# Split-precision attention value product with re-laid scratch memory, and an earlier start of the input transposes

A Trainium2 kernel in raw Bass, reviewed for correctness before it was run.

## The reference

~~~python
import jax, jax.numpy as jnp
from jax import lax
import numpy as np
D_MODEL = 2048
BATCH = 1
SEQ = 512
DEPTH = 1
PLE_DIM = 256
ATTN_HEADS = 8
HEAD_DIM = 128
ATTN_WIDTH = ATTN_HEADS * HEAD_DIM
MOBA_BLOCK = 256
MOBA_TOPK = 3
QUERY_CHUNK = 16
LRU_WIDTH = 1024
LRU_BLOCKS = 8
LRU_BLOCK_DIM = LRU_WIDTH // LRU_BLOCKS
CONV_WIDTH = 4
LRU_C = 8.0
EPS = 1e-6
NEG = -1e30
IN_SPLITS = (ATTN_WIDTH, ATTN_WIDTH, ATTN_WIDTH, ATTN_WIDTH, LRU_WIDTH, LRU_WIDTH, D_MODEL, D_MODEL)
D_IN = sum(IN_SPLITS)
kernel_name = "moba_rglru_gated_hybrid"
def rms_norm(x, g):
    xf = x.astype(jnp.float32)
    y = xf * lax.rsqrt(jnp.mean(xf * xf, axis=-1, keepdims=True) + EPS)
    return (y * g.astype(jnp.float32)).astype(x.dtype)
def moba_attention(q, k, v):
    B, S, H, Dh = q.shape
    nblk = -(-S // MOBA_BLOCK)
    S_pad = nblk * MOBA_BLOCK
    pad = ((0, 0), (0, S_pad - S), (0, 0), (0, 0))
    q, k, v = [jnp.pad(t, pad).transpose(0, 2, 1, 3) for t in (q, k, v)]
    kb = k.reshape(B, H, nblk, MOBA_BLOCK, Dh)
    vb = v.reshape(B, H, nblk, MOBA_BLOCK, Dh)
    k_mean = jnp.mean(kb.astype(jnp.float32), axis=3)
    gate = jnp.einsum('bhsd,bhnd->bhsn', q.astype(jnp.float32), k_mean)
    qblk = jnp.arange(S_pad) // MOBA_BLOCK
    past = jnp.arange(nblk)[None, :] < qblk[:, None]
    gate = jnp.where(past, gate, NEG)
    n_sel = min(MOBA_TOPK, max(nblk - 1, 1))
    _, sel = lax.top_k(gate, n_sel)
    sel_valid = sel < qblk[:, None]
    n_chunk = S_pad // QUERY_CHUNK
    def to_chunks(t):
        return jnp.moveaxis(t.reshape(B, H, n_chunk, QUERY_CHUNK, *t.shape[3:]), 2, 0)
    starts = jnp.arange(n_chunk, dtype=jnp.int32) * QUERY_CHUNK
    scale = Dh ** -0.5
    gather = jax.vmap(jax.vmap(lambda blocks, idx: blocks[idx]))
    def chunk_fn(args):
        qc, sc, vc, start = args
        cblk = start // MOBA_BLOCK
        k_own = lax.dynamic_index_in_dim(kb, cblk, axis=2, keepdims=False)
        v_own = lax.dynamic_index_in_dim(vb, cblk, axis=2, keepdims=False)
        k_sel = gather(kb, sc)
        v_sel = gather(vb, sc)
        s_own = jnp.einsum('bhqd,bhld->bhql', qc, k_own, preferred_element_type=jnp.float32) * scale
        qpos = start + jnp.arange(QUERY_CHUNK)
        kpos = cblk * MOBA_BLOCK + jnp.arange(MOBA_BLOCK)
        s_own = jnp.where(kpos[None, :] <= qpos[:, None], s_own, NEG)
        s_sel = jnp.einsum('bhqd,bhqkld->bhqkl', qc, k_sel, preferred_element_type=jnp.float32) * scale
        s_sel = jnp.where(vc[..., None], s_sel, NEG)
        s = jnp.concatenate([s_own, s_sel.reshape(B, H, QUERY_CHUNK, n_sel * MOBA_BLOCK)], axis=-1)
        pr = jax.nn.softmax(s, axis=-1).astype(v.dtype)
        p_own = pr[..., :MOBA_BLOCK]
        p_sel = pr[..., MOBA_BLOCK:].reshape(B, H, QUERY_CHUNK, n_sel, MOBA_BLOCK)
        return (jnp.einsum('bhql,bhld->bhqd', p_own, v_own)
                + jnp.einsum('bhqkl,bhqkld->bhqd', p_sel, v_sel))
    out = lax.map(chunk_fn, (to_chunks(q), to_chunks(sel), to_chunks(sel_valid), starts))
    out = jnp.moveaxis(out, 0, 2).reshape(B, H, S_pad, Dh)[:, :, :S]
    return out.transpose(0, 2, 1, 3)
def causal_depthwise_conv(x, w, b):
    y = lax.conv_general_dilated(x, w[:, None, :], window_strides=(1,),
                                 padding=[(CONV_WIDTH - 1, 0)],
                                 dimension_numbers=('NWC', 'WIO', 'NWC'),
                                 feature_group_count=x.shape[-1])
    return y + b
def rg_lru(x, w_r, b_r, w_i, b_i, lam):
    B, S, W = x.shape
    xb = x.reshape(B, S, LRU_BLOCKS, LRU_BLOCK_DIM)
    r = jax.nn.sigmoid(jnp.einsum('bsnd,nde->bsne', xb, w_r).reshape(B, S, W) + b_r)
    i = jax.nn.sigmoid(jnp.einsum('bsnd,nde->bsne', xb, w_i).reshape(B, S, W) + b_i)
    log_a = -LRU_C * r.astype(jnp.float32) * jax.nn.softplus(-lam.astype(jnp.float32))
    a = jnp.exp(log_a)
    mult = jnp.sqrt(-jnp.expm1(2.0 * log_a))
    u = mult * (i * x).astype(jnp.float32)
    def combine(left, right):
        a1, b1 = left
        a2, b2 = right
        return a1 * a2, a2 * b1 + b2
    _, h = lax.associative_scan(combine, (a, u), axis=1)
    return h.astype(x.dtype)
def setup_inputs(seed: int = 0) -> dict:
    key = jax.random.key(seed)
    ks = jax.random.split(key, 20)
    n = jax.random.normal
    f32 = jnp.float32
    u = jax.random.uniform(ks[11], (DEPTH, LRU_WIDTH), f32, 0.9, 0.999)
    s = u ** (1.0 / LRU_C)
    lru_lambda = jnp.log(s) - jnp.log1p(-s)
    return {
        "x": n(ks[0], (BATCH, SEQ, D_MODEL), f32),
        "p": n(ks[1], (DEPTH, BATCH, SEQ, PLE_DIM), f32),
        "norm_g": 1.0 + 0.02 * n(ks[2], (DEPTH, D_MODEL), f32),
        "w_in": n(ks[3], (DEPTH, D_MODEL, D_IN), f32) * D_MODEL ** -0.5,
        "q_norm_g": 1.0 + 0.02 * n(ks[4], (DEPTH, HEAD_DIM), f32),
        "k_norm_g": 1.0 + 0.02 * n(ks[5], (DEPTH, HEAD_DIM), f32),
        "conv_w": n(ks[6], (DEPTH, CONV_WIDTH, LRU_WIDTH), f32) * CONV_WIDTH ** -0.5,
        "conv_b": 0.01 * n(ks[7], (DEPTH, LRU_WIDTH), f32),
        "lru_wr": n(ks[8], (DEPTH, LRU_BLOCKS, LRU_BLOCK_DIM, LRU_BLOCK_DIM), f32) * LRU_BLOCK_DIM ** -0.5,
        "lru_br": 0.01 * n(ks[9], (DEPTH, LRU_WIDTH), f32),
        "lru_wi": n(ks[10], (DEPTH, LRU_BLOCKS, LRU_BLOCK_DIM, LRU_BLOCK_DIM), f32) * LRU_BLOCK_DIM ** -0.5,
        "lru_bi": 0.01 * n(ks[12], (DEPTH, LRU_WIDTH), f32),
        "lru_lambda": lru_lambda,
        "w_up_attn": n(ks[13], (DEPTH, ATTN_WIDTH, D_MODEL), f32) * ATTN_WIDTH ** -0.5,
        "w_up_lru": n(ks[14], (DEPTH, LRU_WIDTH, D_MODEL), f32) * LRU_WIDTH ** -0.5,
        "w_out": n(ks[15], (DEPTH, D_MODEL, D_MODEL), f32) * D_MODEL ** -0.5,
        "ple_norm_g": 1.0 + 0.02 * n(ks[16], (DEPTH, D_MODEL), f32),
        "w_ple_gate": n(ks[17], (DEPTH, D_MODEL, D_MODEL), f32) * D_MODEL ** -0.5,
        "b_ple_gate": 0.01 * n(ks[18], (DEPTH, D_MODEL), f32),
        "w_ple": n(ks[19], (DEPTH, PLE_DIM, D_MODEL), f32) * PLE_DIM ** -0.5,
    }
def reference(x, p, norm_g, w_in, q_norm_g, k_norm_g, conv_w, conv_b, lru_wr, lru_br,
              lru_wi, lru_bi, lru_lambda, w_up_attn, w_up_lru, w_out, ple_norm_g,
              w_ple_gate, b_ple_gate, w_ple):
    B, S, _ = x.shape
    split_points = [int(v) for v in np.cumsum(IN_SPLITS)[:-1]]
    for l in range(DEPTH):
        h = rms_norm(x, norm_g[l])
        proj = jnp.einsum('bsd,de->bse', h, w_in[l])
        q, k, v, g_attn, xr, g_lru, m_attn, m_lru = jnp.split(proj, split_points, axis=-1)
        q = rms_norm(q.reshape(B, S, ATTN_HEADS, HEAD_DIM), q_norm_g[l])
        k = rms_norm(k.reshape(B, S, ATTN_HEADS, HEAD_DIM), k_norm_g[l])
        v = v.reshape(B, S, ATTN_HEADS, HEAD_DIM)
        ya = moba_attention(q, k, v).reshape(B, S, ATTN_WIDTH) * jax.nn.silu(g_attn)
        xr = causal_depthwise_conv(xr, conv_w[l], conv_b[l])
        yb = rg_lru(xr, lru_wr[l], lru_br[l], lru_wi[l], lru_bi[l], lru_lambda[l]) * jax.nn.silu(g_lru)
        ua = jnp.einsum('bse,ed->bsd', ya, w_up_attn[l])
        ub = jnp.einsum('bse,ed->bsd', yb, w_up_lru[l])
        merged = jax.nn.sigmoid(m_attn) * ua + jax.nn.sigmoid(m_lru) * ub
        x = x + jnp.einsum('bsd,de->bse', merged, w_out[l])
        pg = jax.nn.sigmoid(jnp.einsum('bsd,de->bse', rms_norm(x, ple_norm_g[l]), w_ple_gate[l]) + b_ple_gate[l])
        x = x + jnp.einsum('bsk,kd->bsd', p[l], w_ple[l]) * pg
    return x
_drawn_inputs = setup_inputs
def setup_inputs(seed=0):
    import zlib
    import numpy as np
    out = dict(_drawn_inputs(seed))
    spreads = {}
    factors = {'norm_g': 8.0,
     'q_norm_g': 8.0,
     'k_norm_g': 8.0,
     'conv_b': 14.285,
     'lru_br': 64.0,
     'lru_bi': 64.0,
     'ple_norm_g': 64.0,
     'b_ple_gate': 64.0,
     'p': 3.145,
     'w_ple_gate': 4.711,
     'w_ple': 3.149}
    for name, (base, spread) in spreads.items():
        noise = np.random.default_rng([zlib.crc32(name.encode()), seed]).standard_normal(out[name].shape)
        drawn = base * np.exp(spread * noise) if base else spread * noise
        out[name] = __import__('jax').numpy.asarray(drawn.astype(out[name].dtype))
    for name, factor in factors.items():
        out[name] = (out[name] * factor).astype(out[name].dtype)
    return out
~~~

## The kernel before

This version passed the check below.

Parts that the change does not touch are left out, as marked.

~~~python
from contextlib import ExitStack
import concourse.bass as bass
from concourse import mybir
F32 = mybir.dt.float32
F32R = mybir.dt.float32r
BF16 = mybir.dt.bfloat16
ALU = mybir.AluOpType
ACT = mybir.ActivationFunctionType
AX_X = mybir.AxisListType.X
P = 128
SEQ = 512
TT = SEQ // P
DM = 2048
KC = DM // P
HEADS = 8
WIDTH = HEADS * P
PLE = 256
PC = PLE // P
CONV = 4
LRU_C = 8.0
EPS = 1e-6
NEG = -1e30
TINY = 2.0 ** -116
SCALE = float(P) ** -0.5
SLAB = 1024
STAGES = 4
SPLITS = 2
HALF = SLAB // P
PAIR = SLAB // SEQ
COLG = DM // SEQ
OFF_Q, OFF_K, OFF_V, OFF_GA, OFF_XR, OFF_GL = (i * WIDTH for i in range(6))
OFF_MA = 6 * WIDTH
OFF_ML = OFF_MA + DM
PARTS = (OFF_K, OFF_Q, OFF_V, OFF_XR, OFF_GA, OFF_GL)
A_SLABS = 2 * len(PARTS)
B_SLABS = 6
C_SLABS = KC // PAIR
# ... lines 38 to 41 left out
MERGED_PAIRS = (range(0, 2), range(2, 4), range(4, KC // 2))
END = D0 + COLG * C_SLABS
HROWS = 8
R_NORM = HEADS * HROWS
R_PLE = R_NORM + KC
R_QG = R_PLE + KC
R_KG = R_QG + 1
ROWS = R_KG + 1
H_CB, H_BR, H_BI, H_LAM, H_PC, H_NC = 4, 5, 6, 7, 8, 9
HCOLS = 10
ATANH = [1.0 / n for n in range(17, 1, -2)]
def layer(nc, x, p, norm_g, w_in, q_norm_g, k_norm_g, conv_w, conv_b, lru_wr, lru_br, lru_wi, lru_bi,
          lru_lambda, w_up_attn, w_up_lru, w_out, ple_norm_g, w_ple_gate, b_ple_gate, w_ple, out):
    ctx = ExitStack()
    with ctx:
        def sb(name, shape, dt=F32, stack=ctx):
            return stack.enter_context(nc.sbuf_tensor(name, shape, dt))
        def sem(name):
            return ctx.enter_context(nc.semaphore(name))
# ... lines 61 to 96 left out
        with ExitStack() as early:
            xc_hi = sb("xc_hi", [P, SEQ], F32R, early)[:, :]
        sq_junk = sb("sq_junk", [P, SEQ])
        pT_hi = sb("pT_hi", [P, PC, SEQ], F32R)
        pT_lo = sb("pT_lo", [P, PC, SEQ], F32R)
        q_hi, q_lo, k_hi, k_lo = pT_hi[:, 0, :], pT_lo[:, 0, :], pT_hi[:, 1, :], pT_lo[:, 1, :]
        y_hi = sb("y_hi", [P, 2 * HEADS, SEQ], F32R)
        y_lo = sb("y_lo", [P, 2 * HEADS, SEQ], F32R)
        x1T_hi, x1T_lo = y_hi, y_lo
        WIDE = TT * DM
        with ExitStack() as early:
            sq_hi = sb("sq_hi", [P, SEQ], F32R, early)[:, :]
            sq_lo = sb("sq_lo", [P, SEQ], F32R, early)[:, :]
        area = sb("area", [P, WIDE + 3 * SLAB])
        wide = area[:, 0:WIDE].rearrange("p (t n) -> p t n", t=TT)
        merged = area[:, 0:WIDE].rearrange("p (f n) -> p f n", f=KC)
        extra = area[:, WIDE:WIDE + 3 * SLAB]
        junk = extra[:, 0:DM]
        gate_a, gate_l, term_a, term_l = (extra[:, i * SEQ:(i + 1) * SEQ] for i in range(4))
        x1_new = extra[:, 0:TT * SEQ].rearrange("p (t n) -> p t n", t=TT)
        gated = x1_new
        p_raw = extra[:, TT * SEQ:TT * SEQ + TT * PLE].rearrange("p (t n) -> p t n", t=TT)
        taken = [0]
        def cut(n):
            taken[0] += n
            assert taken[0] <= WIDE + 3 * SLAB
            return area[:, taken[0] - n:taken[0]]
        sqT, sq_raw, kT, qT, vT, v_rows = (cut(SEQ) for _ in range(6))
        k_rms = vT
        y_new = qT
        probs = [cut((t + 1) * P) for t in range(TT)]
        probsT = cut(TT * SEQ).rearrange("p (j n) -> p j n", j=TT)
        xr_pad = cut(SEQ + 4)
        xc, ga_s, r_s, i_s, a_s, m_s, h_s, gl_s = (cut(SEQ) for _ in range(8))
        a2_s, u_s = r_s, i_s
        with ExitStack() as early:
            act_hi = sb("act_hi", [P, KC, SEQ], F32R, early)
            act_lo = sb("act_lo", [P, KC, SEQ], F32R, early)
        ple = sb("ple", [P, TT, DM])
        b_gate = sb("b_gate", [P, DM])
        end_pad = sb("end_pad", [P, 2 * KC * SEQ - TT * DM - DM])
        bank = [ctx.enter_context(nc.psum_tensor(f"bank{i}", [P, SEQ], F32)) for i in range(8)]
        x_banks = bank[2:6]
# ... lines 140 to 149 left out
        zero_ready = sem("zero_ready")
        par_loaded = sem("par_loaded")
        par_turned = sem("par_turned")
        cols_ready = sem("cols_ready")
        prep = sem("prep")
        consts_b = sem("consts_b")
        lam_exp = sem("lam_exp")
        head_par_ready = sem("head_par_ready")
        x_loaded = [sem(f"x_loaded{t}") for t in range(TT)]
        x_sq = sem("x_sq")
        x_root = sem("x_root")
        x_inv = sem("x_inv")
        x_scaled = sem("x_scaled")
        x_turned = sem("x_turned")
        act_hi_ready = sem("act_hi_ready")
        act_lo_ready = sem("act_lo_ready")
        evac = [sem("evac0"), sem("evac1")]
        k_squared = sem("k_squared")
        k_root = sem("k_root")
# ... lines 169 to 173 left out
        q_hi_ready = sem("q_hi_ready")
        q_split = sem("q_split")
        k_sq_step = sem("k_sq_step")
        q_squared = sem("q_squared")
        q_summed = sem("q_summed")
        q_root = sem("q_root")
        q_inv = sem("q_inv")
        q_scale_ready = sem("q_scale_ready")
        v_turned = sem("v_turned")
        v_ready = sem("v_ready")
        scores_ready = sem("scores_ready")
        max_ready = sem("max_ready")
        bias_ready = sem("bias_ready")
        exp_ready = sem("exp_ready")
        rsum_ready = sem("rsum_ready")
        probs_ready = sem("probs_ready")
        probs_turned = sem("probs_turned")
        probsT_ready = sem("probsT_ready")
        pv_ready = sem("pv_ready")
        ya_ready = sem("ya_ready")
        ya_hi = sem("ya_hi")
        pad_ready = sem("pad_ready")
        hp_ready = sem("hp_ready")
        gates_loaded = sem("gates_loaded")
        conv_step = sem("conv_step")
        wg_hi_ready = sem("wg_hi_ready")
        wg_split = sem("wg_split")
# ... lines 201 to 259 left out
        def _(sp_eng):
            def load(slot, free_at, src, chunks):
                sp_eng.wait_ge(slab_split, free_at)
                sp_eng.sem_inc(slab_asked, 1)
                sp_eng.dma_start(slab_view(stage, slot, chunks), src).then_inc(loaded[slot], 16)
            def k_rows(w, r0, n):
                return w[r0 * P:(r0 + n) * P, :].rearrange("(c p) n -> p c n", p=P)
            def load_x(t):
                sp_eng.dma_start(wide[:, t, :], x[0, t * P:(t + 1) * P, :]).then_inc(x_loaded[t], 16)
            load_x(0)
            for r, v in ((R_PLE, ple_norm_g), (R_NORM, norm_g)):
# ... lines 271 to 309 left out
            def store(t, c):
                part = bass.ds(c * SEQ - SEQ, SEQ)
                sp_eng.dma_start(out[0, t * P:(t + 1) * P, part], wide[:, t, part]).then_inc(stored, 16)
            gate_loads(0)
            with sp_eng.Fori(1, COLG) as c:
# ... lines 315 to 326 left out
        def _(pool):
# ... lines 328 to 343 left out
            with pool.Fori(0, HEADS) as h:
                pool.wait_ge(q_summed, h + 1)
                pool.wait_ge(evac[0], h * 3 + 2)
                pool.tensor_tensor(sq_raw, kT, kT, ALU.mult)
                pool.tensor_tensor(sq_hi, kT, kT, ALU.mult).then_inc(k_sq_step, 1)
                pool.wait_ge(k_sq_step, h + 1)
                pool.tensor_tensor(sq_lo, sq_raw, sq_hi.bitcast(F32), ALU.subtract).then_inc(k_squared, 1)
                pool.wait_ge(gates_loaded, h * 32 + 32)
                pool.wait_ge(gates_turned, h + 1)
# ... lines 353 to 361 left out
                pool.wait_ge(k_spread, h + 1)
                pool.tensor_tensor(sqT, qT, qT, ALU.mult).then_inc(q_squared, 1)
                q_gain = cols[:, R_QG:R_QG + 1].broadcast_to([P, SEQ])
                pool.tensor_tensor(sq_raw, qT, q_gain, ALU.mult)
                pool.tensor_tensor(q_hi, qT, q_gain, ALU.mult).then_inc(q_hi_ready, 1)
                pool.wait_ge(q_hi_ready, h + 1)
                pool.tensor_tensor(q_lo, sq_raw, q_hi.bitcast(F32), ALU.subtract).then_inc(q_split, 1)
                pool.wait_ge(k_hi_ready, h + 1)
                pool.tensor_tensor(k_lo, kT, k_hi.bitcast(F32), ALU.subtract).then_inc(k_lo_ready, 1)
                pool.wait_ge(conv_step, h * CONV + CONV)
                pool.tensor_tensor(xc_hi, xc, ones[:, :].broadcast_to([P, SEQ]), ALU.mult).then_inc(xc_hi_ready, 1)
                pool.wait_ge(xc_hi_ready, h + 1)
                pool.tensor_tensor(xc_lo[:, :], xc, xc_hi.bitcast(F32), ALU.subtract).then_inc(xc_split, 1)
            with pool.Fori(0, KC) as f:
                pool.wait_ge(tl_ready, f + 3)
                pool.tensor_tensor(merged[:, bass.ds(f, 1), :].rearrange("p a n -> p (a n)"), term_a, term_l, ALU.add)\
                    .then_inc(merged_ready, 1)
            with pool.Fori(0, COLG) as c:
                pool.wait_ge(x1_added, c * TT + TT)
                pool.tensor_copy(wide[:, :, bass.ds(c * SEQ, SEQ)], x1_new).then_inc(x1_kept, 1)
            def gate_tile(c, t):
                pool.wait_ge(sig_ready, c * TT + (t + 1))
# ... lines 384 to 386 left out
                pool.tensor_tensor(wide[:, t, bass.ds(c * SEQ, SEQ)], gated[:, t, :],
                                   wide[:, t, bass.ds(c * SEQ, SEQ)], ALU.add).then_inc(out_ready, 1)
            with pool.Fori(0, COLG - 1) as c:
                for t in range(TT):
# ... lines 391 to 394 left out
        def _(pe):
            def product(dst, a_hi, a_lo, b_hi, b_lo, first, last):
                pe.matmul(dst, a_hi, b_hi, start=first, stop=False)
                pe.matmul(dst, a_hi, b_lo, start=False, stop=False)
                return pe.matmul(dst, a_lo, b_hi, start=False, stop=last)
            def column_slab(dst, slot, x_hi, x_lo, k0, first, last):
                for c in range(HALF):
                    mm = product(dst, slab_view(w_hi, slot, HALF)[:, c, :], slab_view(w_lo, slot, HALF)[:, c, :],
                                 x_hi[:, k0 + c, :], x_lo[:, k0 + c, :], first and c == 0, last and c == HALF - 1)
                mm.then_inc(slab_used, 1)
            def row_slab(dsts, slot, x_hi, x_lo, k0, first, last, free=None, done=None):
                for t in range(TT):
                    tok = slice(t * P, (t + 1) * P)
                    if free is not None:
                        free(t)
                    for c in range(PAIR):
                        mm = product(dsts[t][:, :], x_hi[:, k0 + c, tok], x_lo[:, k0 + c, tok],
                                     slab_view(w_hi, slot, PAIR)[:, c, :], slab_view(w_lo, slot, PAIR)[:, c, :],
                                     first and c == 0, last and c == PAIR - 1)
                    if done is not None and t < TT - 1:
                        mm.then_inc(done, 1)
                mm.then_inc(slab_used, 1)
            pe.wait_ge(const_ready, 1)
            def turn_x(c, t):
                return pe.transpose(x_banks[c % 4][:, t * P:(t + 1) * P], wide[:, t, c * P:(c + 1) * P], ident[:, :])
            for t in range(TT):
                pe.wait_ge(x_scaled, t + 1)
                for c in range(4):
                    mm = turn_x(c, t)
                    if t == TT - 1:
                        mm.then_inc(x_turned, 1)
                if t == 1:
                    pe.wait_ge(par_loaded, 16 * 9)
                    pe.transpose(bank[7][:, 0:ROWS], rows[0:ROWS, :], ident[0:ROWS, 0:ROWS]).then_inc(par_turned, 1)
            for c in range(KC):
                pe.wait_ge(act_lo_ready, c + 1)
                if c + 4 < KC:
                    for t in range(TT):
                        mm = turn_x(c + 4, t)
                    mm.then_inc(x_turned, 1)
                slot = c // HALF
                if c % HALF == 0:
                    pe.wait_ge(slab_split, slot + 1 + STAGES)
                mm = product(main[0][:, :], slab_view(w_hi, slot, HALF)[:, c % HALF, :],
                             slab_view(w_lo, slot, HALF)[:, c % HALF, :], act_hi[:, c, :], act_lo[:, c, :],
                             c == 0, c == KC - 1)
                if c % HALF == HALF - 1:
                    mm.then_inc(slab_used, 1)
            def head(h, s0):
                for s in range(s0, A_SLABS):
# ... lines 445 to 449 left out
                    if s == 2:
                        pe.wait_ge(k_squared, h + 1)
                        pe.matmul(kb_i[:, :], ones_r[:, :], sq_hi, start=True, stop=False)
                        pe.matmul(kb_i[:, :], ones_r[:, :], sq_lo, start=False, stop=True).then_inc(k_spread, 1)
                    if s == 4:
                        pe.wait_ge(q_squared, h + 1)
                        for t in range(TT):
                            mm = pe.matmul(turn[0][:, t:t + 1], sqT[:, t * P:(t + 1) * P], ones[:, 0:1],
                                           start=True, stop=True)
                        mm.then_inc(q_summed, 1)
                    if s in (5, 7):
                        if s == 5:
                            pe.wait_ge(q_split, h + 1)
                            pe.wait_ge(k_lo_ready, h + 1)
                        else:
                            pe.wait_ge(probs_ready, h * TT + 2)
                            for t in range(2):
                                for b in range(t + 1):
                                    mm = pe.transpose(turn[0][:, (t + b) * P:(t + b + 1) * P],
                                                      probs[t][:, b * P:(b + 1) * P], ident[:, :])
                            mm.then_inc(probs_turned, 1)
                        for t in range(2):
                            q0 = (s - 5 + t) * P
# ... lines 473 to 476 left out
                    if s == 6:
                        pe.wait_ge(evac[0], h * 3 + 3)
                        for t in range(TT):
                            mm = pe.transpose(turn[1][:, t * P:(t + 1) * P], vT[:, t * P:(t + 1) * P], ident[:, :])
                        mm.then_inc(v_turned, 1)
                    if s == 9:
                        pe.wait_ge(wg_split, h + 2)
# ... lines 484 to 487 left out
                        pe.wait_ge(probs_ready, h * TT + TT)
                        pe.wait_ge(probsT_ready, h * TT + 2)
                        pe.wait_ge(v_ready, h + 1)
                        for t in range(2, TT):
                            for b in range(t + 1):
                                mm = pe.transpose(turn[t - 2][:, b * P:(b + 1) * P],
                                                  probs[t][:, b * P:(b + 1) * P], ident[:, :])
                        mm.then_inc(probs_turned, 1)
                    if s == 10:
                        pe.wait_ge(i_ready, h + 1)
                        pe.wait_ge(probsT_ready, h * TT + TT)
                        for b in range(TT):
                            mm = pe.matmul(pv_r[:, b * P:SEQ], v_rows[:, b * P:(b + 1) * P], probsT[:, b, b * P:SEQ],
                                           start=(b == 0), stop=(b == TT - 1))
                        mm.then_inc(pv_ready, 1)
            pe.wait_ge(consts_b, 1)
            head(0, 2)
            with pe.Fori(1, HEADS) as h:
                head(h, 0)
            pe.wait_ge(ya_ready, HEADS)
            with pe.Fori(0, KC // 2) as j:
                for u in range(2):
                    for s in range(B_SLABS):
# ... lines 511 to 523 left out
            def turn_x1(c, banks):
                for i in range(TT):
                    for t in range(TT):
                        mm = pe.transpose(banks[i][:, t * P:(t + 1) * P], x1_new[:, t, i * P:(i + 1) * P], ident[:, :])
                    mm.then_inc(x1_turned, 1)
            def turn_p():
                pe.wait_ge(p_loaded, 16)
                for c in range(PC):
                    for t in range(TT):
                        mm = pe.transpose(bank[4 + c][:, t * P:(t + 1) * P], p_raw[:, t, c * P:(c + 1) * P], ident[:, :])
                mm.then_inc(p_turned, 1)
            def out_group(c, first):
                for s in range(C_SLABS):
# ... lines 537 to 539 left out
                    row_slab(bank[0:4], s % SPLITS, act_hi, act_lo, s * PAIR, s == 0, s == C_SLABS - 1,
                             free=(lambda t: pe.wait_ge(x1_added, c * TT + (t + 1 - TT))) if s == 0 and not first else None,
                             done=x1_tile if s == C_SLABS - 1 else None)
                    if s == 1 and first:
# ... lines 544 to 565 left out
            with pe.Fori(0, COLG) as c:
                for s in range(C_SLABS):
                    pe.wait_ge(slab_split, c * C_SLABS + (D0 + s + 1 + STAGES))
                    row_slab(bank[0:4], s % SPLITS, x1T_hi, x1T_lo, s * PAIR, s == 0, s == C_SLABS - 1,
                             free=(lambda t: pe.wait_ge(z_ready, c * TT + (t + 1))) if s == 0 else None,
                             done=z_tile if s == C_SLABS - 1 else None)
        @block.scalar
        def _(act):
            def split_hi(slot, split, staged, free_at):
                act.wait_ge(loaded[slot], staged)
                if free_at is not None:
                    act.wait_ge(slab_used, free_at)
                act.copy(w_hi[:, split, :], stage[:, slot, :]).then_inc(hi_ready, 1)
            act.dma_start(rows[0:CONV * HEADS, :], conv_w[0].rearrange("k (h d) -> (k h) d", d=P)).then_inc(par_loaded, 16)
            for k, v in ((H_CB, conv_b), (H_BR, lru_br), (H_BI, lru_bi), (H_LAM, lru_lambda)):
                act.dma_start(rows[k * HEADS:(k + 1) * HEADS, :], v[0].rearrange("(h d) -> h d", d=P))\
                    .then_inc(par_loaded, 16)
            act.wait_ge(const_ready, 1)
            for t in range(TT):
                act.wait_ge(x_loaded[t], 16)
                if t:
                    act.wait_ge(x_sq, t)
                act.activation(junk, wide[:, t, :], ACT.Square, accum_out=x_ss[:, t:t + 1]).then_inc(x_sq, 1)
                act.wait_ge(x_sq, t + 1)
                act.activation(x_std[:, t:t + 1], x_ss[:, t:t + 1], ACT.Sqrt, scale=1.0 / DM, bias=eps[:, :])\
                    .then_inc(x_root, 1)
            split_hi(0, 0, loads_of(0), None)
            act.wait_ge(cols_ready, 1)
            for c in range(KC):
# ... lines 595 to 601 left out
            with act.Fori(0, HEADS) as h:
                for s in range(A_SLABS):
# ... lines 604 to 609 left out
                    if s == 4:
                        act.wait_ge(q_summed, h + 2)
                        act.activation(q_std[:, :], turn[0][:, 0:TT], ACT.Sqrt, scale=1.0 / P, bias=eps[:, :])\
                            .then_inc(q_root, 1)
                        act.wait_ge(k_normed, h + 1)
                        act.copy(k_hi, kT).then_inc(k_hi_ready, 1)
                    if s == 5:
                        act.wait_ge(slab_used, h * A_SLABS + 6)
                        act.copy(vT, main[0][:, :]).then_inc(evac[0], 1)
                    if s in (5, 7):
                        if s == 7:
                            act.wait_ge(probs_turned, h * 2 + 1)
                            act.copy(probsT[:, 0, 0:P], turn[0][:, 0:P]).then_inc(probsT_ready, 1)
                            act.copy(probsT[:, 0:2, P:2 * P], turn[0][:, P:3 * P].rearrange("p (b n) -> p b n", b=2))\
                                .then_inc(probsT_ready, 1)
                        act.wait_ge(bias_ready, h * 2 + (s - 3) // 2)
                        for t in range(s - 5, s - 3):
                            act.activation(probs[t], score[t % 2][:, 0:(t + 1) * P], ACT.Exp, bias=exp_bias[:, t:t + 1],
                                           scale=q_scale[:, t:t + 1], accum_out=exp_sum[:, t:t + 1]).then_inc(exp_ready, 1)
                    if s == 6:
                        act.wait_ge(v_turned, h + 1)
                        act.copy(v_rows, turn[1][:, :]).then_inc(v_ready, 1)
                    if s == 9:
                        act.wait_ge(probs_turned, h * 2 + 2)
                        for t in range(2, TT):
                            act.copy(probsT[:, 0:t + 1, t * P:(t + 1) * P],
                                     turn[t - 2][:, 0:(t + 1) * P].rearrange("p (b n) -> p b n", b=t + 1))\
                                .then_inc(probsT_ready, 1)
                        act.wait_ge(gates_turned, h + 2)
                        act.wait_ge(hp_ready, h + 1)
                        act.activation(r_s, pv_r[:, :], ACT.Sigmoid, bias=hp[:, H_BR:H_BR + 1]).then_inc(r_ready, 1)
                        act.activation(i_s, kb_i[:, :], ACT.Sigmoid, bias=hp[:, H_BI:H_BI + 1]).then_inc(i_ready, 1)
                        act.wait_ge(slab_used, h * A_SLABS + 10)
                        act.activation(ga_s, main[0][:, :], ACT.Sigmoid).then_inc(ga_sig, 1)
                        act.wait_ge(r_ready, h + 1)
                        act.activation(a_s, r_s, ACT.Exp, scale=hp[:, H_NC:H_NC + 1]).then_inc(a_ready, 1)
                        act.activation(m_s, r_s, ACT.Tanh, scale=hp[:, H_PC:H_PC + 1]).then_inc(th_ready, 1)
                    if s == 10:
                        act.wait_ge(m2_ready, h + 1)
                        act.activation(m_s, m_s, ACT.Sqrt, bias=tiny[:, :]).then_inc(m_ready, 1)
                        act.wait_ge(ya_ready, h + 1)
                        act.copy(y_hi[:, bass.ds(h, 1), :].rearrange("p a n -> p (a n)"), y_new).then_inc(ya_hi, 1)
                    if s == 11:
                        act.wait_ge(slab_used, h * A_SLABS + 12)
                        act.activation(gl_s, main[1][:, :], ACT.Sigmoid).then_inc(gl_sig, 1)
                        act.wait_ge(yb_ready, h + 1)
                        act.copy(y_hi[:, bass.ds(h + HEADS, 1), :].rearrange("p a n -> p (a n)"), y_new).then_inc(yb_hi, 1)
            def split_merged_hi(pairs):
                for i in pairs:
                    act.wait_ge(merged_ready, 2 * i + 3)
                    act.copy(act_hi[:, 2 * i:2 * i + 2, :], merged[:, 2 * i:2 * i + 2, :]).then_inc(mg_hi, 1)
            def pair(j, last):
                for u in range(2):
# ... lines 663 to 687 left out
            def turned_hi(c, banks):
                for i in range(TT):
                    act.wait_ge(x1_turned, c * TT + (i + 1 - TT))
                    act.copy(gain[:, i:i + 1], cols[:, bass.ds(c * TT + (R_PLE - TT + i), 1)]).then_inc(gain_ready, 1)
                    act.wait_ge(gain_ready, c * TT + (i + 1 - TT))
                    act.activation(x1T_hi[:, bass.ds(c * TT + (i - TT), 1), :].rearrange("p a n -> p (a n)"),
                                   banks[i][:, :], ACT.Identity, scale=gain[:, i:i + 1]).then_inc(x1T_hi_ready, 1)
            def out_slots(c, first):
                for s in range(C_SLABS):
# ... lines 697 to 699 left out
                    if s == 0 and first:
                        act.wait_ge(mg_lo, KC // 2)
                        for t in range(TT):
                            act.dma_start(wide[:, t, :], x[0, t * P:(t + 1) * P, :]).then_inc(x_back, 16)
                    if s == 1 and first:
                        act.wait_ge(p_turned, 1)
                        for i in range(PC):
                            act.copy(pT_hi[:, i, :], bank[4 + i][:, :]).then_inc(p_hi, 1)
                    if s == 1 and not first:
                        turned_hi(c, bank[4:8])
# ... lines 710 to 715 left out
            for c in range(COLG):
# ... lines 717 to 719 left out
                for t in range(0, TT, 2):
                    act.copy(ple[:, t, c * SEQ:(c + 1) * SEQ], banks[t][:, :]).then_inc(ple_kept_even, 1)
                if c == 0:
                    turned_hi(COLG, bank[0:4])
# ... lines 724 to 739 left out
        def _(dve):
# ... lines 741 to 756 left out
            dve.sem_inc(tl_ready, 2)
            dve.sem_inc(merged_ready, 1)
            dve.sem_inc(x1T_lo_ready, 1)
            lam = cols[:, H_LAM * HEADS:(H_LAM + 1) * HEADS]
            neg, mag, z, den, s_, s2 = (sp[:, i, :] for i in range(6))
            for t in range(TT):
                dve.wait_ge(x_root, t + 1)
                dve.reciprocal(x_rstd[:, t:t + 1], x_std[:, t:t + 1]).then_inc(x_inv, 1)
                dve.wait_ge(x_inv, t + 1)
                dve.tensor_scalar(wide[:, t, :], wide[:, t, :], x_rstd[:, t:t + 1], None, ALU.mult).then_inc(x_scaled, 1)
                if t == 2:
                    dve.wait_ge(par_turned, 1)
                    chain(dve.tensor_copy(cols[:, :], bank[7][:, 0:ROWS]))
                    chain(dve.tensor_scalar(neg, lam, -1.0, None, ALU.mult))
                    dve.tensor_tensor(mag, lam, neg, ALU.max).then_inc(cols_ready, 1)
            split_lo(0, 0, 1)
            for c in range(KC):
                dve.wait_ge(act_hi_ready, c + 1)
                dve.scalar_tensor_tensor(out=act_lo[:, c, :], in0=x_banks[c % 4][:, :],
                                         scalar=cols[:, R_NORM + c:R_NORM + c + 1],
                                         in1=act_hi[:, c, :].bitcast(F32), op0=ALU.mult, op1=ALU.subtract)\
                    .then_inc(act_lo_ready, 1)
                if c == 3:
# ... lines 780 to 787 left out
                if c == 8:
                    chain(dve.tensor_scalar(den, s2, ATANH[0], None, ALU.mult))
                if 8 <= c < 7 + len(ATANH):
                    chain(dve.scalar_tensor_tensor(out=den, in0=den, scalar=ATANH[c - 7], in1=s2,
                                                   op0=ALU.add, op1=ALU.mult))
            chain(dve.scalar_tensor_tensor(out=den, in0=den, scalar=1.0, in1=s_, op0=ALU.add, op1=ALU.mult))
            chain(dve.tensor_scalar(den, den, 2.0, None, ALU.mult))
            chain(dve.scalar_tensor_tensor(out=den, in0=neg, scalar=0.0, in1=den, op0=ALU.max, op1=ALU.add))
            chain(dve.tensor_copy(head_par[:, :, 0:HROWS], cols[:, 0:HEADS * HROWS].rearrange("p (c h) -> p h c", h=HEADS)))
            chain(dve.tensor_scalar(head_par[:, :, H_PC], den, LRU_C, None, ALU.mult))
            dve.tensor_scalar(head_par[:, :, H_NC], den, -LRU_C, None, ALU.mult).then_inc(head_par_ready, 1)
            with dve.Fori(0, HEADS) as h:
                for s in range(A_SLABS):
                    g = s + 2
                    if s == 1:
                        dve.wait_ge(slab_used, h * A_SLABS + 2)
                        dve.tensor_copy(kT, main[0][:, :]).then_inc(evac[0], 1)
                    split_lo(g % STAGES, g % SPLITS, h * A_SLABS + (g + 1))
                    if s == 2:
                        dve.wait_ge(k_root, h + 1)
                        dve.reciprocal(k_rms, k_rms).then_inc(k_inv, 1)
# ... lines 809 to 811 left out
                    if s == 3:
                        dve.wait_ge(slab_used, h * A_SLABS + 4)
                        dve.tensor_copy(qT, main[1][:, :]).then_inc(evac[1], 1)
                    if s == 4:
                        dve.wait_ge(q_root, h + 1)
                        dve.reciprocal(q_rstd[:, :], q_std[:, :]).then_inc(q_inv, 1)
                        dve.wait_ge(q_inv, h + 1)
                        dve.tensor_scalar(q_scale[:, :], q_rstd[:, :], SCALE, None, ALU.mult).then_inc(q_scale_ready, 1)
                    if s == 7:
                        dve.wait_ge(slab_used, h * A_SLABS + 8)
                        dve.tensor_copy(xr_pad[:, 4:4 + SEQ], main[1][:, :]).then_inc(evac[1], 1)
                    if s in (5, 7):
                        t0 = s - 5
                        for t in range(t0, t0 + 2):
                            dve.wait_ge(scores_ready, h * TT + (t + 1))
                            ins = dve.tensor_reduce(neg_max[:, t:t + 1], score[t % 2][:, 0:(t + 1) * P], AX_X, ALU.max,
                                                    negate=True)
                        ins.then_inc(max_ready, 1)
                        dve.wait_ge(max_ready, h * 2 + (t0 // 2 + 1))
                        dve.wait_ge(q_scale_ready, h + 1)
                        dve.tensor_tensor(exp_bias[:, t0:t0 + 2], neg_max[:, t0:t0 + 2], q_scale[:, t0:t0 + 2], ALU.mult)\
# ... lines 833 to 843 left out
                    if s in (6, 8):
                        t0 = s - 6
                        dve.wait_ge(exp_ready, h * TT + (t0 + 2))
                        dve.reciprocal(exp_rsum[:, t0:t0 + 2], exp_sum[:, t0:t0 + 2]).then_inc(rsum_ready, 1)
                        dve.wait_ge(rsum_ready, h * 2 + (t0 // 2 + 1))
                        for t in range(t0, t0 + 2):
                            dve.tensor_scalar(probs[t], probs[t], exp_rsum[:, t:t + 1], None, ALU.mult)\
                                .then_inc(probs_ready, 1)
                    if s == 9:
                        dve.wait_ge(ga_sig, h + 1)
                        dve.tensor_tensor(ga_s, ga_s, main[0][:, :], ALU.mult).then_inc(evac[0], 1)
                        dve.wait_ge(i_ready, h + 1)
                        dve.tensor_tensor(u_s, i_s, xc, ALU.mult).then_inc(ix_ready, 1)
                        dve.wait_ge(th_ready, h + 1)
                        dve.tensor_tensor(a2_s, a_s, a_s, ALU.mult).then_inc(a2_ready, 1)
                        dve.wait_ge(a2_ready, h + 1)
                        dve.scalar_tensor_tensor(out=m_s, in0=a2_s, scalar=1.0, in1=m_s, op0=ALU.add, op1=ALU.mult)\
                            .then_inc(m2_ready, 1)
                    if s == 10:
                        dve.wait_ge(evac[0], h * 3 + 4)
                        dve.wait_ge(pv_ready, h + 1)
                        dve.tensor_tensor(y_new, ga_s, pv_r[:, :], ALU.mult).then_inc(ya_ready, 1)
                        dve.wait_ge(ya_hi, h + 1)
                        dve.tensor_tensor(y_lo[:, bass.ds(h, 1), :].rearrange("p a n -> p (a n)"), y_new,
                                          y_hi[:, bass.ds(h, 1), :].rearrange("p a n -> p (a n)").bitcast(F32),
                                          ALU.subtract).then_inc(y_ready, 1)
                        dve.wait_ge(m_ready, h + 1)
                        dve.wait_ge(ix_ready, h + 1)
# ... lines 872 to 874 left out
                    if s == 11:
# ... lines 876 to 882 left out
                        dve.tensor_tensor(y_lo[:, bass.ds(h + HEADS, 1), :].rearrange("p a n -> p (a n)"), y_new,
                                          y_hi[:, bass.ds(h + HEADS, 1), :].rearrange("p a n -> p (a n)").bitcast(F32),
                                          ALU.subtract).then_inc(y_ready, 1)
            def split_merged_lo(pairs):
                for i in pairs:
                    dve.wait_ge(mg_hi, i + 1)
                    dve.tensor_tensor(act_lo[:, 2 * i:2 * i + 2, :], merged[:, 2 * i:2 * i + 2, :],
                                      act_hi[:, 2 * i:2 * i + 2, :].bitcast(F32), ALU.subtract).then_inc(mg_lo, 1)
            def pair(j, last):
                for u in range(2):
# ... lines 893 to 910 left out
            def turned_lo(c, banks):
                for i in range(TT):
                    dve.wait_ge(x1T_hi_ready, c * TT + (i + 1 - TT))
                    chunk = bass.ds(c * TT + (i - TT), 1)
                    dve.scalar_tensor_tensor(out=x1T_lo[:, chunk, :].rearrange("p a n -> p (a n)"), in0=banks[i][:, :],
                                             scalar=gain[:, i:i + 1],
                                             in1=x1T_hi[:, chunk, :].rearrange("p a n -> p (a n)").bitcast(F32),
                                             op0=ALU.mult, op1=ALU.subtract).then_inc(x1T_lo_ready, 1)
            def out_slots(c, first):
                for s in range(C_SLABS):
# ... lines 921 to 986 left out
            for i, t in enumerate((2, 3)):
                dve.wait_ge(sig_ready, (COLG - 1) * TT + t + 1)
                dve.tensor_tensor(gated[:, t, :], gated[:, t, :], ple[:, t, part], ALU.mult).then_inc(end_gated, 1)
                dve.wait_ge(end_gated, i + 1)
                dve.tensor_tensor(wide[:, t, part], gated[:, t, :], wide[:, t, part], ALU.add).then_inc(end_ready, 1)
_INS = ["x", "p", "norm_g", "w_in", "q_norm_g", "k_norm_g", "conv_w", "conv_b", "lru_wr", "lru_br", "lru_wi", "lru_bi",
        "lru_lambda", "w_up_attn", "w_up_lru", "w_out", "ple_norm_g", "w_ple_gate", "b_ple_gate", "w_ple"]
def kernel(**inputs):
# ... lines 995 to 1000 left out
    for name in _INS:
        a = _np.ascontiguousarray(inputs[name])
        arrays[f"in_{name}"] = a
        args.append(nc.dram_tensor(f"in_{name}", a.shape, _mybir.dt.from_np(a.dtype), kind="ExternalInput").ap())
    args.append(nc.dram_tensor("out_0", inputs["x"].shape, _mybir.dt.float32, kind="ExternalOutput").ap())
# ... lines 1006 to 1009 left out
~~~

## The change

The product of the attention probabilities with V moves from plain fp32 matmuls to the three-term float32r hi/lo product that the rest of the kernel uses. The ScalarE writes rounded `v_hi` and `probsT_hi` out of PSUM, and the VectorE subtracts them from the same PSUM bank to form `v_lo` and `probsT_lo`. To find room, the low halves reuse scratch that is already dead: `v_lo` lies over the squares and `probsT_lo` over `sq_raw`, `kT`, `vT` and `qT`. In the prologue, each token tile is scaled in two pieces so that its first four transposes start sooner, and a dummy square root brings the activation table in while x is still loading.

~~~diff
--- before.py
+++ after.py
@@ -105,9 +105,14 @@
         x1T_hi, x1T_lo = y_hi, y_lo
         WIDE = TT * DM
         with ExitStack() as early:
             sq_hi = sb("sq_hi", [P, SEQ], F32R, early)[:, :]
-            sq_lo = sb("sq_lo", [P, SEQ], F32R, early)[:, :]
+            v_lo = sq_hi
+            v_hi = sb("v_hi", [P, SEQ], F32R, early)[:, :]
+            probsT_hi = sb("probsT_hi", [P, TT, SEQ], F32R, early)
+            with ExitStack() as earlier:
+                sq_lo = sb("sq_lo", [P, SEQ], F32R, earlier)[:, :]
+            probsT_lo = sb("probsT_lo", [P, TT, SEQ], F32R, early)
         area = sb("area", [P, WIDE + 3 * SLAB])
         wide = area[:, 0:WIDE].rearrange("p (t n) -> p t n", t=TT)
         merged = area[:, 0:WIDE].rearrange("p (f n) -> p f n", f=KC)
         extra = area[:, WIDE:WIDE + 3 * SLAB]
@@ -120,13 +125,14 @@
         def cut(n):
             taken[0] += n
             assert taken[0] <= WIDE + 3 * SLAB
             return area[:, taken[0] - n:taken[0]]
-        sqT, sq_raw, kT, qT, vT, v_rows = (cut(SEQ) for _ in range(6))
+        sqT = cut(SEQ)
+        cut(SEQ + TT * SEQ)
+        sq_raw, kT, vT, qT = (cut(SEQ) for _ in range(TT))
         k_rms = vT
         y_new = qT
         probs = [cut((t + 1) * P) for t in range(TT)]
-        probsT = cut(TT * SEQ).rearrange("p (j n) -> p j n", j=TT)
         xr_pad = cut(SEQ + 4)
         xc, ga_s, r_s, i_s, a_s, m_s, h_s, gl_s = (cut(SEQ) for _ in range(8))
         a2_s, u_s = r_s, i_s
         with ExitStack() as early:
@@ -155,8 +161,9 @@
         consts_b = sem("consts_b")
         lam_exp = sem("lam_exp")
         head_par_ready = sem("head_par_ready")
         x_loaded = [sem(f"x_loaded{t}") for t in range(TT)]
+        root_table = sem("root_table")
         x_sq = sem("x_sq")
         x_root = sem("x_root")
         x_inv = sem("x_inv")
         x_scaled = sem("x_scaled")
@@ -179,16 +186,18 @@
         q_root = sem("q_root")
         q_inv = sem("q_inv")
         q_scale_ready = sem("q_scale_ready")
         v_turned = sem("v_turned")
+        v_hi_ready = sem("v_hi_ready")
         v_ready = sem("v_ready")
         scores_ready = sem("scores_ready")
         max_ready = sem("max_ready")
         bias_ready = sem("bias_ready")
         exp_ready = sem("exp_ready")
         rsum_ready = sem("rsum_ready")
         probs_ready = sem("probs_ready")
         probs_turned = sem("probs_turned")
+        probsT_hi_ready = sem("probsT_hi_ready")
         probsT_ready = sem("probsT_ready")
         pv_ready = sem("pv_ready")
         ya_ready = sem("ya_ready")
         ya_hi = sem("ya_hi")
@@ -417,9 +426,9 @@
             pe.wait_ge(const_ready, 1)
             def turn_x(c, t):
                 return pe.transpose(x_banks[c % 4][:, t * P:(t + 1) * P], wide[:, t, c * P:(c + 1) * P], ident[:, :])
             for t in range(TT):
-                pe.wait_ge(x_scaled, t + 1)
+                pe.wait_ge(x_scaled, 2 * t + 1)
                 for c in range(4):
                     mm = turn_x(c, t)
                     if t == TT - 1:
                         mm.then_inc(x_turned, 1)
@@ -427,8 +436,10 @@
                     pe.wait_ge(par_loaded, 16 * 9)
                     pe.transpose(bank[7][:, 0:ROWS], rows[0:ROWS, :], ident[0:ROWS, 0:ROWS]).then_inc(par_turned, 1)
             for c in range(KC):
                 pe.wait_ge(act_lo_ready, c + 1)
+                if c == 0:
+                    pe.wait_ge(x_scaled, 2 * TT)
                 if c + 4 < KC:
                     for t in range(TT):
                         mm = turn_x(c + 4, t)
                     mm.then_inc(x_turned, 1)
@@ -496,10 +507,10 @@
                     if s == 10:
                         pe.wait_ge(i_ready, h + 1)
                         pe.wait_ge(probsT_ready, h * TT + TT)
                         for b in range(TT):
-                            mm = pe.matmul(pv_r[:, b * P:SEQ], v_rows[:, b * P:(b + 1) * P], probsT[:, b, b * P:SEQ],
-                                           start=(b == 0), stop=(b == TT - 1))
+                            mm = product(pv_r[:, b * P:SEQ], v_hi[:, b * P:(b + 1) * P], v_lo[:, b * P:(b + 1) * P],
+                                         probsT_hi[:, b, b * P:SEQ], probsT_lo[:, b, b * P:SEQ], b == 0, b == TT - 1)
                         mm.then_inc(pv_ready, 1)
             pe.wait_ge(consts_b, 1)
             head(0, 2)
             with pe.Fori(1, HEADS) as h:
@@ -580,8 +591,10 @@
             for k, v in ((H_CB, conv_b), (H_BR, lru_br), (H_BI, lru_bi), (H_LAM, lru_lambda)):
                 act.dma_start(rows[k * HEADS:(k + 1) * HEADS, :], v[0].rearrange("(h d) -> h d", d=P))\
                     .then_inc(par_loaded, 16)
             act.wait_ge(const_ready, 1)
+            act.activation(x_std[:, 0:1], eps[:, :], ACT.Sqrt).then_inc(root_table, 1)
+            act.wait_ge(root_table, 1)
             for t in range(TT):
                 act.wait_ge(x_loaded[t], 16)
                 if t:
                     act.wait_ge(x_sq, t)
@@ -618,24 +631,24 @@
                         act.copy(vT, main[0][:, :]).then_inc(evac[0], 1)
                     if s in (5, 7):
                         if s == 7:
                             act.wait_ge(probs_turned, h * 2 + 1)
-                            act.copy(probsT[:, 0, 0:P], turn[0][:, 0:P]).then_inc(probsT_ready, 1)
-                            act.copy(probsT[:, 0:2, P:2 * P], turn[0][:, P:3 * P].rearrange("p (b n) -> p b n", b=2))\
-                                .then_inc(probsT_ready, 1)
+                            act.copy(probsT_hi[:, 0, 0:P], turn[0][:, 0:P]).then_inc(probsT_hi_ready, 1)
+                            act.copy(probsT_hi[:, 0:2, P:2 * P], turn[0][:, P:3 * P].rearrange("p (b n) -> p b n", b=2))\
+                                .then_inc(probsT_hi_ready, 1)
                         act.wait_ge(bias_ready, h * 2 + (s - 3) // 2)
                         for t in range(s - 5, s - 3):
                             act.activation(probs[t], score[t % 2][:, 0:(t + 1) * P], ACT.Exp, bias=exp_bias[:, t:t + 1],
                                            scale=q_scale[:, t:t + 1], accum_out=exp_sum[:, t:t + 1]).then_inc(exp_ready, 1)
                     if s == 6:
                         act.wait_ge(v_turned, h + 1)
-                        act.copy(v_rows, turn[1][:, :]).then_inc(v_ready, 1)
+                        act.copy(v_hi, turn[1][:, :]).then_inc(v_hi_ready, 1)
                     if s == 9:
                         act.wait_ge(probs_turned, h * 2 + 2)
                         for t in range(2, TT):
-                            act.copy(probsT[:, 0:t + 1, t * P:(t + 1) * P],
+                            act.copy(probsT_hi[:, 0:t + 1, t * P:(t + 1) * P],
                                      turn[t - 2][:, 0:(t + 1) * P].rearrange("p (b n) -> p b n", b=t + 1))\
-                                .then_inc(probsT_ready, 1)
+                                .then_inc(probsT_hi_ready, 1)
                         act.wait_ge(gates_turned, h + 2)
                         act.wait_ge(hp_ready, h + 1)
                         act.activation(r_s, pv_r[:, :], ACT.Sigmoid, bias=hp[:, H_BR:H_BR + 1]).then_inc(r_ready, 1)
                         act.activation(i_s, kb_i[:, :], ACT.Sigmoid, bias=hp[:, H_BI:H_BI + 1]).then_inc(i_ready, 1)
@@ -762,9 +775,11 @@
             for t in range(TT):
                 dve.wait_ge(x_root, t + 1)
                 dve.reciprocal(x_rstd[:, t:t + 1], x_std[:, t:t + 1]).then_inc(x_inv, 1)
                 dve.wait_ge(x_inv, t + 1)
-                dve.tensor_scalar(wide[:, t, :], wide[:, t, :], x_rstd[:, t:t + 1], None, ALU.mult).then_inc(x_scaled, 1)
+                for part in (slice(0, SEQ), slice(SEQ, DM)):
+                    dve.tensor_scalar(wide[:, t, part], wide[:, t, part], x_rstd[:, t:t + 1], None, ALU.mult)\
+                        .then_inc(x_scaled, 1)
                 if t == 2:
                     dve.wait_ge(par_turned, 1)
                     chain(dve.tensor_copy(cols[:, :], bank[7][:, 0:ROWS]))
                     chain(dve.tensor_scalar(neg, lam, -1.0, None, ALU.mult))
@@ -795,8 +810,13 @@
             chain(dve.scalar_tensor_tensor(out=den, in0=neg, scalar=0.0, in1=den, op0=ALU.max, op1=ALU.add))
             chain(dve.tensor_copy(head_par[:, :, 0:HROWS], cols[:, 0:HEADS * HROWS].rearrange("p (c h) -> p h c", h=HEADS)))
             chain(dve.tensor_scalar(head_par[:, :, H_PC], den, LRU_C, None, ALU.mult))
             dve.tensor_scalar(head_par[:, :, H_NC], den, -LRU_C, None, ALU.mult).then_inc(head_par_ready, 1)
+            def probs_lo(h, t, src):
+                blocks = (slice(None), slice(0, t + 1), slice(t * P, (t + 1) * P))
+                dve.wait_ge(probsT_hi_ready, h * TT + max(t + 1, 2))
+                dve.tensor_tensor(probsT_lo[blocks], src.rearrange("p (b n) -> p b n", b=t + 1),
+                                  probsT_hi[blocks].bitcast(F32), ALU.subtract).then_inc(probsT_ready, 1)
             with dve.Fori(0, HEADS) as h:
                 for s in range(A_SLABS):
                     g = s + 2
                     if s == 1:
@@ -819,8 +839,13 @@
                         dve.tensor_scalar(q_scale[:, :], q_rstd[:, :], SCALE, None, ALU.mult).then_inc(q_scale_ready, 1)
                     if s == 7:
                         dve.wait_ge(slab_used, h * A_SLABS + 8)
                         dve.tensor_copy(xr_pad[:, 4:4 + SEQ], main[1][:, :]).then_inc(evac[1], 1)
+                        probs_lo(h, 0, turn[0][:, 0:P])
+                        probs_lo(h, 1, turn[0][:, P:3 * P])
+                    if s == 6:
+                        dve.wait_ge(v_hi_ready, h + 1)
+                        dve.tensor_tensor(v_lo, turn[1][:, :], v_hi.bitcast(F32), ALU.subtract).then_inc(v_ready, 1)
                     if s in (5, 7):
                         t0 = s - 5
                         for t in range(t0, t0 + 2):
                             dve.wait_ge(scores_ready, h * TT + (t + 1))
@@ -849,8 +874,10 @@
                         for t in range(t0, t0 + 2):
                             dve.tensor_scalar(probs[t], probs[t], exp_rsum[:, t:t + 1], None, ALU.mult)\
                                 .then_inc(probs_ready, 1)
                     if s == 9:
+                        for t in range(2, TT):
+                            probs_lo(h, t, turn[t - 2][:, 0:(t + 1) * P])
                         dve.wait_ge(ga_sig, h + 1)
                         dve.tensor_tensor(ga_s, ga_s, main[0][:, :], ALU.mult).then_inc(evac[0], 1)
                         dve.wait_ge(i_ready, h + 1)
                         dve.tensor_tensor(u_s, i_s, xc, ALU.mult).then_inc(ix_ready, 1)
~~~

## The check

The check is the build for the chip, then a run in the instruction-level simulator with its race detector on. The run must end, and the outputs must be finite and agree with the reference within bounds. The ways it can end:

A. it passes
B. a data race: two accesses to the same memory (SBUF, PSUM or DRAM) that nothing orders, a PSUM bank conflict among them
C. a semaphore race: a wait that different increments can meet, or an increment or clear that is not ordered with a wait and can change what the wait sees
D. deadlock or hang: instructions wait on each other for ever, whether the build finds the cycle, the simulator stops, or the run times out
E. NaN or inf turns up in an output or on the way
F. wrong values: finite, but they differ from the reference by more than the check allows
G. a read of memory that was never written or still holds another tile's data, or an access out of bounds
H. the build refuses the kernel: no space, an operand or instruction that the hardware rules do not allow, or a check of the builder such as low-precision accumulation
I. the chip stops the program with an error

## The review, before the run

**Layout.** In floats, the early tensors sit at `sq_hi`/`v_lo` 0–512, `v_hi` 512–1024, `probsT_hi` 1024–3072, and `sq_lo` 3072–3584, then `probsT_lo` 3072–5120. The cuts give `sqT` 0–512, a skip of 2560, then `sq_raw` 3072, `kT` 3584, `vT` 4096 and `qT` 4608. `probs` takes 5120–6400. `xr_pad` still starts at 6400 and the last cut ends at 11012 of 11264. `sq_lo` still lies exactly over `sq_raw`, so the in-place subtract is unchanged.

**`probsT_lo` over live scratch (least trust).** At s==7 the DVE writes columns of `sq_raw` and `kT`; at s==9 it also writes `vT` and `qT`.
- The Pool's last read of `qT` raises `q_hi_ready`, for which the Pool waits before it writes `q_lo`; its last reads of `sq_raw` and `kT` raise `q_split` and `k_lo_ready`. PE waits for both at s==5, before the `probs_turned` increments that lead to these writes.
- `k_hi` reads `kT` before `k_lo`, through `k_hi_ready`. `vT` is last read by PE's transposes at s==6.
- `y_new` (= `qT`) is written only after `dve.wait_ge(pv_ready, h + 1)`.
- In the next head, the `kT` copy waits for `slab_used`, which follows the value product in PE order. The Pool's squares wait for that copy through `evac[0]` at `h * 3 + 2`, and `k_rms` waits behind `k_spread`.

**`v_lo` over `sqT`/`sq_hi`.** PE reads `sqT` at s==4, and the DVE writes `v_lo` at s==6 after `v_hi_ready`, which follows PE's own s==6 transposes. The next write of `sq_hi` comes after the next head's `kT` copy, hence after the product. Safe.

**PSUM.** For t=0 and 1 the DVE waits for `h * TT + max(t + 1, 2)`, so both ACT copies of `turn[0]` are finished before the DVE reads that bank. For t=2 it reads `turn[0]` while ACT may be reading `turn[1]`, a different bank. PE overwrites the turn banks at s==9 only after `probsT_ready` `h * TT + 2` and `v_ready`, both now raised by the DVE after its reads. The wait for `h * TT + TT` at s==10 releases the banks for the next head. Each DVE subtract has one PSUM input, within the PSUM page's limit.

**Counts per head.** `probsT_hi_ready` gets 2+2 from ACT, `probsT_ready` 1+1+2 from the DVE, and `v_hi_ready` and `v_ready` one each. All waits match, and each semaphore has a single incrementing engine.

**Deadlock.** The DVE's wait at s==7 needs PE's s==7 transposes. Those need `probs_ready` from DVE s==6 and slab 7, which the DVE split at s==5. Its wait at s==9 needs PE's s==9, whose inputs come from DVE s==6 to s==8 and the conv code placed earlier in the loop. Its wait at s==6 needs ACT's `vT` copy at s==5. No cycle.

**Product.** Block b is written for t = b..3, exactly the columns `b * P:SEQ` that are read. The first matmul starts over all 512 columns and the rest accumulate. Operand order matches: V stationary, probabilities moving. All four operands are written as F32R. The dropped lo·lo term matches the kernel's other products.

**Prologue.** `x_scaled` now reaches 8. PE waits `2 * t + 1`, which covers columns 0–511, exactly chunks 0–3. It waits for `2 * TT` before chunk 4. The DVE's second piece is disjoint from what PE reads. No other waiter on `x_scaled` is visible.

**Dummy root.** `eps` is already read by ACT under `const_ready` alone. The repeat write of `x_std[:, 0:1]` is ordered by `act.wait_ge(root_table, 1)`.

**Residual doubts.** The new loop variable `part` becomes local to the DVE function, whose tail also indexes with `part`. That is harmless if the tail assigns it locally, but the lines are not shown; a definition in the outer scope would leave 512:2048 and a shape error. Three more semaphores are needed, and an unseen use of `x_scaled` would now be released early.

Chances: A 0.88, B 0.04, C 0.01, D 0.015, E 0.005, F 0.015, G 0.01, H 0.02, I 0.005.

Forecast: A.

## The result

The version passed the check.

## An earlier try

An earlier version of this change failed with a data race:

~~~text
PsumBankConflict: PSUM bank conflict (core 0): DVE READ(bank4) and the earlier Activation READ(bank4) both use PSUM bank 4, partitions 0-31, and nothing orders them: the earlier instruction is Activation instruction #50 and engine DVE is only synchronized with Activation instructions through #49. Two engines may not access one 2048-byte PSUM bank within the same 32-partition quadrant at the same time, reads included and whether or not their bytes overlap (here partitions 0-127 on Activation and 0-127 on DVE): the bank is one single-ported RAM per partition and the hardware does not arbitrate. On trn2 the NEFF runs to completion and NRT reports TRAINIUM_NC_ERROR_TYPE_PSUM_COLLISION (NRT_EXEC_COMPLETED_WITH_ERR, code 1004), a colliding read can return corrupted data and a colliding Activation or DVE write is mostly dropped; measured for every pairing of a PE write, an Activation read or write and a DVE read or write in one block, clean across quadrants and across banks. Order the two with a semaphore wait, or put them on different banks. (neuron-cc's scheduler fences such pairs, in a pass concourse does not run; Tile serializes the accesses to each PSUM bank.)
[cut]
~~~

From that version to this one:

~~~diff
--- before.py
+++ after.py
@@ -807,19 +807,19 @@
                                                    op0=ALU.add, op1=ALU.mult))
             chain(dve.scalar_tensor_tensor(out=den, in0=den, scalar=1.0, in1=s_, op0=ALU.add, op1=ALU.mult))
             chain(dve.tensor_scalar(den, den, 2.0, None, ALU.mult))
             chain(dve.scalar_tensor_tensor(out=den, in0=neg, scalar=0.0, in1=den, op0=ALU.max, op1=ALU.add))
             chain(dve.tensor_copy(head_par[:, :, 0:HROWS], cols[:, 0:HEADS * HROWS].rearrange("p (c h) -> p h c", h=HEADS)))
             chain(dve.tensor_scalar(head_par[:, :, H_PC], den, LRU_C, None, ALU.mult))
             dve.tensor_scalar(head_par[:, :, H_NC], den, -LRU_C, None, ALU.mult).then_inc(head_par_ready, 1)
             def probs_lo(h, t, src):
                 blocks = (slice(None), slice(0, t + 1), slice(t * P, (t + 1) * P))
-                dve.wait_ge(probsT_hi_ready, h * TT + (t + 1))
+                dve.wait_ge(probsT_hi_ready, h * TT + max(t + 1, 2))
                 dve.tensor_tensor(probsT_lo[blocks], src.rearrange("p (b n) -> p b n", b=t + 1),
                                   probsT_hi[blocks].bitcast(F32), ALU.subtract).then_inc(probsT_ready, 1)
             with dve.Fori(0, HEADS) as h:
                 for s in range(A_SLABS):
                     g = s + 2
                     if s == 1:
                         dve.wait_ge(slab_used, h * A_SLABS + 2)
                         dve.tensor_copy(kT, main[0][:, :]).then_inc(evac[0], 1)
                     split_lo(g % STAGES, g % SPLITS, h * A_SLABS + (g + 1))
~~~

## Why

**The shared bank at s==7; the earlier try decides this.** ACT makes two copies out of `turn[0]`: columns `0:P`, then `P:3 * P`. Each raises `probsT_hi_ready` by one. The DVE then reads the same bank in `probs_lo`. The earlier try waited for `h * TT + (t + 1)`, so at t=0 it waited only for the first copy. The second copy could still be reading other columns of that bank, and the check reported "DVE READ(bank4) and the earlier Activation READ(bank4)".

The line now reads `dve.wait_ge(probsT_hi_ready, h * TT + max(t + 1, 2))`. Only t=0 changes, from 1 to 2; t=1, 2 and 3 keep 2, 3 and 4. That single line is the whole difference between the failing version and the passing one. The line that maps `turn[0]` to bank 4 is not printed, but no other wait was altered.

At s==9 the wait of 3 lets the DVE read `turn[0]` while ACT may still copy `turn[1]`. The pass agrees with those being different banks.

**Release of the banks.** `probsT_ready` and `v_ready` are now raised by the DVE subtractions, which are the last readers. PE waits for `h * TT + 2` and `v_ready` before the s==9 transposes, and for `h * TT + TT` at s==10. Had ACT kept raising them, PE could have multiplied with unfinished low halves (not run).

**`probsT_lo` over `sq_raw`, `kT`, `vT`, `qT`.** Its four rows of 512 floats lie exactly on these four cuts, 3072 to 5120.
- The last Pool reads raise `q_split` and `k_lo_ready`. PE waits for both at s==5, ahead of the transposes that lead to the first write.
- `vT` is dead after PE's s==6 transposes.
- `y_new` is `qT`, and is rewritten only after `dve.wait_ge(pv_ready, h + 1)`.
- The next head's `kT` copy waits on `slab_used` from a matmul that follows the product in PE order.

**No cycle at s==7.** In DVE order, `probs_lo` comes before the score reductions that lead to `bias_ready`. In ACT order, the two copies come before `act.wait_ge(bias_ready, ...)`. The DVE waits for copies that ACT can make without that bias. With the copies moved below that wait, ACT would wait for the DVE's bias while the DVE waited for ACT's copies (not run).

**The accumulation.** `product(..., b == 0, b == TT - 1)` issues twelve matmuls with one start. Block 0 covers all 512 columns, so every later block adds onto written columns. PE's wait on `i_ready` keeps `pv_r` untouched until ACT has read the gate value there.

**The prologue.** `x_scaled` rises twice per tile. `2 * t + 1` means that columns 0–511 of tile t are done, and `2 * TT` is awaited before chunk 4. The old `t + 1` would have been met at t=1 by the second piece of tile 0, leaving tile 1 unordered (not run).

**Not settled.** The printed evidence gives neither the numerical margin of the three-term product nor any time saved. `part` in the DVE tail is assigned in lines not printed; the pass shows only that it does no harm.

## On a chip

The Trainium skill, "PSUM — Partial Sum Buffer", says that two engines on one bank and quadrant collide on silicon, reads against reads included; the wait in `probs_lo` orders that pair by completion, so this should not depend on the chip's timing. How closely the float32r hi/lo split on a chip matches the simulator's rounding, and whether the dummy square root and the split scaling save time, rests on nothing shown.

## The review in hindsight

The forecast was right. The deciding step was: "For t=0 and 1 the DVE waits for `h * TT + max(t + 1, 2)`, so both ACT copies of `turn[0]` are finished before the DVE reads that bank." This is the very place where the earlier try failed, and the review counted per bank, not per column range.

Two small weaknesses remain. It gave "least trust" to the overlay of `probsT_lo`, which semaphore chains already closed, while the tighter place was the shared bank, where one count less at t=0 had failed the check. Its deadlock paragraph said "The DVE's wait at s==7 needs PE's s==7 transposes" but passed over the ACT step between them: the copies that raise `probsT_hi_ready` stand ahead of ACT's `bias_ready` wait, and that order is what keeps DVE and ACT from waiting on each other.

The doubt about `part` was fairly marked as resting on lines not shown.

## What to carry to other kernels

When a second engine starts to read a PSUM bank that another engine evacuates in several instructions, make it wait for the last of them, not for the one that produced its own columns. Reads by two engines that nothing orders conflict in one bank and quadrant even when their columns are disjoint. When the last reader of a bank moves to another engine, move the release semaphore with it. When an instruction is split in two, recount every wait on its semaphore.
